# A change to a kernel

A Trainium2 kernel in Tile. Each change is traced through the code before it is run; then its result is given, and at the end why.

## The inputs

From the reference program:

~~~python
D_MODEL = 1024
BATCH = 1
SEQ = 1024
DEPTH = 2
N_MIXERS = 2
N_ATTN_LAYERS = (DEPTH + 1) // 2
N_HGRN_LAYERS = DEPTH // 2
ATTN_HEAD_DIM = 64
ATTN_HEADS = D_MODEL // ATTN_HEAD_DIM
DILATED_PATTERNS = ((128, 1), (512, 4), (2048, 16))
N_GROUPS = len(DILATED_PATTERNS)
ROPE_THETA = 10000.0
HGRN_EXPAND = 128
HGRN_HEADS = D_MODEL // HGRN_EXPAND
HGRN_DK = HGRN_EXPAND
HGRN_DV = D_MODEL // HGRN_HEADS
HGRN_CHUNK = 64
D_FF = 4 * D_MODEL
LN_EPS = 1e-5
RMS_EPS = 1e-6
DEEPNORM_ALPHA = (2 * DEPTH) ** 0.25
DEEPNORM_BETA = (8 * DEPTH) ** -0.25
kernel_name = 'hybrid_dilated_attn_hgrn2_deepnorm'
F32 = jnp.float32
_drawn_inputs = setup_inputs
def setup_inputs(seed: int = 0) -> dict:
    key = jax.random.key(seed)
    ks = jax.random.split(key, 13)
    d_attn_in = N_GROUPS * 3 * ATTN_HEADS * ATTN_HEAD_DIM
    d_attn_out = ATTN_HEADS * ATTN_HEAD_DIM
    d_hgrn_in = 2 * HGRN_HEADS * HGRN_DK + HGRN_HEADS * HGRN_DV
    d_hgrn_out = HGRN_HEADS * HGRN_DV
    nrm = lambda k, shape, scale: jax.random.normal(k, shape, F32) * scale
    return {
        'x': nrm(ks[0], (BATCH, SEQ, D_MODEL), 1.0),
        'attn_w_in': nrm(ks[1], (N_ATTN_LAYERS, D_MODEL, d_attn_in), D_MODEL ** -0.5),
        'attn_w_out': nrm(ks[2], (N_ATTN_LAYERS, d_attn_out, D_MODEL), d_attn_out ** -0.5 * DEEPNORM_BETA),
        'hgrn_w_in': nrm(ks[3], (N_HGRN_LAYERS, D_MODEL, d_hgrn_in), D_MODEL ** -0.5),
        'hgrn_w_out': nrm(ks[4], (N_HGRN_LAYERS, d_hgrn_out, D_MODEL), d_hgrn_out ** -0.5 * DEEPNORM_BETA),
        'hgrn_norm_g': 1.0 + nrm(ks[5], (N_HGRN_LAYERS, d_hgrn_out), 0.02),
        'lb_logits': nrm(ks[6], (DEPTH, HGRN_HEADS * HGRN_DK), 0.1),
        'ln_mix_g': 1.0 + nrm(ks[7], (DEPTH, D_MODEL), 0.02),
        'ln_mix_b': nrm(ks[8], (DEPTH, D_MODEL), 0.02),
        'ln_ffn_g': 1.0 + nrm(ks[9], (DEPTH, D_MODEL), 0.02),
        'ln_ffn_b': nrm(ks[10], (DEPTH, D_MODEL), 0.02),
        'ffn_w_up': nrm(ks[11], (DEPTH, D_MODEL, D_FF), D_MODEL ** -0.5),
        'ffn_w_down': nrm(ks[12], (DEPTH, D_FF, D_MODEL), D_FF ** -0.5 * DEEPNORM_BETA),
    }
def setup_inputs(seed=0):
    import zlib
    import numpy as np
    out = dict(_drawn_inputs(seed))
    spreads = {}
    factors = {'hgrn_norm_g': 60.239, 'lb_logits': 8.0}
    for name, (base, spread) in spreads.items():
        noise = np.random.default_rng([zlib.crc32(name.encode()), seed]).standard_normal(out[name].shape)
        drawn = base * np.exp(spread * noise) if base else spread * noise
        out[name] = __import__('jax').numpy.asarray(drawn.astype(out[name].dtype))
    for name, factor in factors.items():
        out[name] = (out[name] * factor).astype(out[name].dtype)
    return out
~~~

## The kernel

This version passes the check below.

~~~python
import math
from contextlib import ExitStack
import concourse.bass as bass
import concourse.tile as tile
from concourse import mybir
from concourse.masks import make_identity
from concourse._compat import with_exitstack
F32 = mybir.dt.float32
F32R = mybir.dt.float32r
U8 = mybir.dt.uint8
AF = mybir.ActivationFunctionType
ALU = mybir.AluOpType
AX = mybir.AxisListType
P = 128
D = 1024
S = 1024
NK = D // P
HD = 64
NPAIR = 8
DIL = (1, 4, 16)
NG = 3
FF = 4096
NFF = FF // P
ALPHA = 4 ** 0.25
LN_EPS = 1e-5
RMS_EPS = 1e-6
CH = 64
NCH = S // CH
NSLOT = 30
@with_exitstack
def trunk_kernel(
    ctx: ExitStack,
    tc: tile.TileContext,
    x: bass.AP,
    xT: bass.AP,
    w_attn: bass.AP,
    w_attn_out: bass.AP,
    w_hgrn: bass.AP,
    w_hgrn_out: bass.AP,
    hgrn_g: bass.AP,
    lb_logits: bass.AP,
    ln_mix_g: bass.AP,
    ln_mix_b: bass.AP,
    ln_ffn_g: bass.AP,
    ln_ffn_b: bass.AP,
    w_up: bass.AP,
    w_down: bass.AP,
    cos_t: bass.AP,
    sin_t: bass.AP,
    masks: bass.AP,
    cmask: bass.AP,
    smask: bass.AP,
    out: bass.AP,
):
    nc = tc.nc
    cp = ctx.enter_context(tc.tile_pool(name="cp", bufs=1))
    xp = ctx.enter_context(tc.tile_pool(name="xp", bufs=1))
    up = ctx.enter_context(tc.tile_pool(name="up", bufs=NSLOT))
    wp = ctx.enter_context(tc.tile_pool(name="wp", bufs=3))
    sp = ctx.enter_context(tc.tile_pool(name="sp", bufs=4))
    ps = ctx.enter_context(tc.tile_pool(name="ps", bufs=1, space=bass.MemoryType.PSUM))
    dp = ctx.enter_context(tc.tile_pool(name="dp", bufs=1, space=bass.MemoryType.DRAM))
    def U(name, dt=F32):
        return up.tile([P, 1024], dt, name=name, tag="u")
    def bank(tag, name):
        return ps.tile([P, 512], F32, name=name, tag=tag, bufs={"mm": 3, "s": 2, "pt": 2, "o": 1}[tag])
    def small(shape, name, bufs=4):
        return sp.tile(shape, F32, name=name, tag=name, bufs=bufs)
    act = nc.scalar.activation
    nc.scalar.preload_act_table_set("natural_log_exp_and_others")
    ident = cp.tile([P, P], F32, name="ident")
    make_identity(nc, ident)
    eps_ln = cp.tile([P, 1], F32, name="eps_ln")
    nc.gpsimd.memset(eps_ln, LN_EPS)
    eps_rms = cp.tile([P, 1], F32, name="eps_rms")
    nc.gpsimd.memset(eps_rms, RMS_EPS)
    one = cp.tile([P, 1], F32, name="one")
    nc.gpsimd.memset(one, 1.0)
    def split(raw, hi, lo):
        act(hi, raw, AF.Copy)
        nc.vector.tensor_sub(lo, raw, hi.bitcast(F32))
    def w_load(ap, name):
        raw = U(name + "r")
        nc.sync.dma_start(raw, ap)
        hi = U(name + "h", F32R)
        lo = U(name + "l", F32R)
        split(raw, hi, lo)
        return hi, lo
    def new_xT(half, name):
        return (xp.tile([P, NK, 512], F32R, name=f"{name}h{half}", tag=f"xh{half}"),
                xp.tile([P, NK, 512], F32R, name=f"{name}l{half}", tag=f"xl{half}"))
    def proj(w, xs):
        wh = w[0].rearrange("p (k c) -> p k c", c=P)
        wl = w[1].rearrange("p (k c) -> p k c", c=P)
        o = bank("mm", "pmm")
        for k in range(NK):
            nc.tensor.matmul(o, wh[:, k], xs[0][:, k], start=k == 0, stop=False)
            nc.tensor.matmul(o, wh[:, k], xs[1][:, k], start=False, stop=False)
            nc.tensor.matmul(o, wl[:, k], xs[0][:, k], start=False, stop=k == NK - 1)
        return o
    def rows(ps_t, a, w, t, dm, ks, start, stop):
        n = len(ks)
        for i, k in enumerate(ks):
            ah, al = a[k]
            wh, wl = w[k]
            c = slice(dm * 512, dm * 512 + 512)
            nc.tensor.matmul(ps_t, ah(t), wh[:, c], start=start and i == 0, stop=False)
            nc.tensor.matmul(ps_t, ah(t), wl[:, c], start=False, stop=False)
            nc.tensor.matmul(ps_t, al(t), wh[:, c], start=False, stop=stop and i == n - 1)
    def bcast_rows(ap, name):
        t = U(name)
        nc.sync.dma_start(t, ap.rearrange("(o d) -> o d", o=1).broadcast_to([P, D]))
        return t
    def ln_math(z, gB, bB):
        st = small([P, 2, 6], "lnst")
        for i in range(2):
            nc.vector.bn_stats(st[:, i], z[:, i * 512:(i + 1) * 512])
        mv = small([P, 2], "lnmv")
        nc.vector.bn_aggr(mv, st)
        w = small([P, 4], "lnw")
        act(w[:, 0:1], mv[:, 1:2], AF.Ln, bias=eps_ln)
        act(w[:, 1:2], w[:, 0:1], AF.Exp, scale=-0.5)
        r = w[:, 1:2]
        nc.vector.tensor_scalar(w[:, 2:3], mv[:, 1:2], LN_EPS, r, op0=ALU.add, op1=ALU.mult)
        nc.vector.tensor_scalar(w[:, 2:3], w[:, 2:3], r, -0.5, op0=ALU.mult, op1=ALU.mult)
        nc.vector.tensor_scalar(w[:, 3:4], w[:, 2:3], 1.5, r, op0=ALU.add, op1=ALU.mult)
        nb = small([P, 1], "lnnb")
        nc.vector.tensor_scalar(nb, mv[:, 0:1], w[:, 3:4], -1.0, op0=ALU.mult, op1=ALU.mult)
        act(z, z, AF.Identity, bias=nb, scale=w[:, 3:4])
        nc.vector.tensor_mul(z, z, gB)
        nc.gpsimd.tensor_add(z, z, bB)
    def ln_tr(t, z, xs):
        hi, lo = xs[t // 4]
        c = slice((t % 4) * P, (t % 4) * P + P)
        for j in range(2):
            pt = bank("pt", "lnpt")
            for i in range(4):
                k = j * 4 + i
                nc.tensor.transpose(pt[:, i * P:(i + 1) * P], z[:, k * P:(k + 1) * P], ident)
            pv = pt.rearrange("p (k c) -> p k c", c=P)
            act(hi[:, j * 4:j * 4 + 4, c], pv, AF.Copy)
            nc.vector.tensor_sub(lo[:, j * 4:j * 4 + 4, c], pv, hi[:, j * 4:j * 4 + 4, c].bitcast(F32))
    def attention():
        cosT = U("cosT")
        sinT = U("sinT")
        xs = []
        for h in range(2):
            xs.append(new_xT(h, "x"))
        w0 = []
        for h in range(2):
            for kk in range(4):
                raw = U("xraw")
                nc.sync.dma_start(raw, xT[h, :, kk * 1024:(kk + 1) * 1024])
                split(raw.rearrange("p (k c) -> p k c", c=512), xs[h][0][:, kk * 2:kk * 2 + 2],
                      xs[h][1][:, kk * 2:kk * 2 + 2])
                if h == 0 and kk == 0:
                    w0.append(w_load(w_attn[0], "w"))
        nc.sync.dma_start(cosT, cos_t)
        nc.sync.dma_start(sinT, sin_t)
        mask = cp.tile([P, 384], F32, name="mask")
        nc.sync.dma_start(mask, masks)
        ml = cp.tile([P, 2, NG, 256], F32, name="ml")
        nc.gpsimd.memset(ml, 1.0)
        fdram = dp.tile([2 * NPAIR, NG, S], F32, name="fdram")
        mdram = dp.tile([4, 2, NG * 4, S], F32, name="mdram")
        units = [(qd * 2 + pl, g) for qd in range(4) for pl in range(2) for g in range(NG)]
        blocks = []
        for (pr, g) in units:
            for t in range(3):
                blocks.append((g * 3 + t) * NPAIR + pr)
        loaded = {}
        def prefetch(i):
            if i < len(blocks) and i not in loaded:
                loaded[i] = w0[0] if i == 0 else w_load(w_attn[blocks[i]], "w")
        def cls(tl, g):
            d = DIL[g]
            return tl if d == 1 else tl.rearrange("p (r n) -> p n r", r=d)
        def nat(ap, g):
            d = DIL[g]
            return ap if d == 1 else ap.rearrange("p (n r) -> p n r", r=d)
        def rope(e, g, nm):
            rot = U("rot")
            for b4 in range(4):
                o = (b4 ^ 1) * 32
                nc.sync.dma_start(rot[b4 * 32:b4 * 32 + 32, :], e[o:o + 32, :])
            qT = U(nm)
            nc.vector.tensor_mul(cls(qT, g), nat(e, g), nat(cosT, g))
            nc.gpsimd.tensor_mul(rot, rot, sinT)
            nc.vector.tensor_add(cls(qT, g), cls(qT, g), nat(rot, g))
            return qT
        def pieces(pr, g, qT, kT, vT, og, sS):
            hc = g * 4 + (pr % 2) * 2
            st = {}
            def has_prev(b):
                return (g == 0 and b > 0) or (g == 1 and b % 2 == 1)
            def vtrans():
                vn = U("vn")
                for j in range(2):
                    pt = bank("pt", "vpt")
                    for i in range(4):
                        b = j * 4 + i
                        nc.tensor.transpose(pt[:, i * P:(i + 1) * P], vT[:, b * P:(b + 1) * P], ident)
                    nc.vector.tensor_copy(vn[:, j * 512:(j + 1) * 512], pt)
                st["vn"] = vn
            def qk(b0):
                sb = [bank("s", "s").rearrange("p (b k) -> p b k", b=2) for _ in range(2)]
                for j in range(2):
                    b = b0 + j
                    prev = has_prev(b)
                    n = 256 if prev else 128
                    k0 = (b - 1 if prev else b) * P
                    for h in range(2):
                        nc.tensor.matmul(sb[h][:, j, :n], qT[h * HD:(h + 1) * HD, b * P:(b + 1) * P],
                                         kT[h * HD:(h + 1) * HD, k0:k0 + n], start=True, stop=True,
                                         skip_group_check=True)
                for j in range(2):
                    b = b0 + j
                    prev = has_prev(b)
                    n = 256 if prev else 128
                    m = mask[:, 0:256] if prev else (mask[:, 256:384] if g == 2 else mask[:, 128:256])
                    p = wp.tile([P, 2, 256], F32, name="p", tag="p")
                    for h in range(2):
                        nm = sS[:, 0, hc + h, b:b + 1]
                        nc.vector.tensor_tensor_reduce(p[:, h, :n], sb[h][:, j, :n], m, -0.125, 3.0e38,
                                                       op0=ALU.add, op1=ALU.min, accum_out=nm)
                    for h in range(2):
                        act(p[:, h, :n], p[:, h, :n], AF.Exp, bias=sS[:, 0, hc + h, b:b + 1], scale=-1.0,
                            accum_out=sS[:, 1, hc + h, b:b + 1])
                    st["p", b] = p
            def ptr(b):
                p = st.pop(("p", b))
                nb = 2 if has_prev(b) else 1
                pt = bank("pt", "ppt")
                for h in range(2):
                    for i in range(nb):
                        nc.tensor.transpose(pt[:, (h * nb + i) * P:(h * nb + i + 1) * P],
                                            p[:, h, i * P:(i + 1) * P], ident)
                pts = wp.tile([P, 512], F32, name="pts", tag="pts")
                if b % 2:
                    nc.vector.tensor_copy(pts[:, :2 * nb * P], pt[:, :2 * nb * P])
                else:
                    act(pts[:, :2 * nb * P], pt[:, :2 * nb * P], AF.Copy)
                st["pt", b] = pts
            def pv(b):
                if b % 4 == 0:
                    st["o"] = bank("o", "o")
                o = st["o"]
                pts = st.pop(("pt", b))
                nb = 2 if has_prev(b) else 1
                for i in range(nb):
                    kb = b - nb + 1 + i
                    for h in range(2):
                        nc.tensor.matmul(o[h * HD:(h + 1) * HD, (b % 4) * P:(b % 4 + 1) * P],
                                         st["vn"][:, kb * P + h * HD:kb * P + (h + 1) * HD],
                                         pts[:, (h * nb + i) * P:(h * nb + i + 1) * P],
                                         start=i == 0, stop=i == nb - 1, skip_group_check=True)
                if b % 4 == 3:
                    hb = b // 4
                    d = DIL[g]
                    if d == 1:
                        act(og[:, hb * 512:(hb + 1) * 512], o, AF.Copy)
                    else:
                        r = d // 2
                        act(og.rearrange("p (n r) -> p r n", r=d)[:, hb * r:(hb + 1) * r, :],
                            o.rearrange("p (r n) -> p r n", r=r), AF.Copy)
            return [
                [vtrans, lambda: qk(0)],
                [lambda: ptr(0), lambda: ptr(1), lambda: qk(2)],
                [lambda: pv(0), lambda: pv(1), lambda: ptr(2), lambda: ptr(3), lambda: qk(4)],
                [lambda: pv(2), lambda: pv(3), lambda: ptr(4), lambda: ptr(5), lambda: qk(6)],
                [lambda: pv(4), lambda: pv(5), lambda: ptr(6), lambda: ptr(7)],
                [lambda: pv(6), lambda: pv(7)],
            ]
        def combine_tr(qd, sS):
            pt = bank("pt", "mpt")
            for w in range(2):
                nc.tensor.transpose(pt[:96, w * P:(w + 1) * P], sS[:, w].rearrange("p a b -> p (a b)"), ident)
            sr = wp.tile([96, 256], F32, name="sr", tag="p")
            nc.vector.tensor_copy(sr, pt[:96, 0:256])
            for w in range(2):
                nc.sync.dma_start(mdram[qd, w].rearrange("a (b q) -> (a b) q", q=P), sr[:, w * P:(w + 1) * P])
            for g in range(NG):
                d = DIL[g]
                n = 256 // d
                for w in range(2):
                    for i in range(4):
                        dst = ml[32 * i:32 * i + 4, w, g, :]
                        src = mdram[qd, w, g * 4:g * 4 + 4, :]
                        if d == 1:
                            nc.sync.dma_start(dst, src[:, i * 256:(i + 1) * 256])
                        else:
                            nc.sync.dma_start(dst.rearrange("p (r n) -> p r n", r=d),
                                              src.rearrange("p (r n) -> p r n", r=d)[:, :, i * n:(i + 1) * n])
        def combine(qd, ogs, oN):
            def cv(tl, g):
                d = DIL[g]
                return tl if d == 1 else tl.rearrange("p (r n) -> p n r", r=d)
            m = ml[:, 0]
            l = ml[:, 1]
            v = nc.vector
            mn = wp.tile([P, 256], F32, name="mn", tag="p")
            v.tensor_tensor(nat(mn, 1), nat(m[:, 0], 1), cv(m[:, 1], 1), op=ALU.min)
            v.tensor_tensor(nat(mn, 2), nat(mn, 2), cv(m[:, 2], 2), op=ALU.min)
            for g in range(NG):
                v.tensor_sub(cv(m[:, g], g), nat(mn, g), cv(m[:, g], g))
            act(m, m, AF.Exp)
            v.tensor_mul(l, l, m)
            den = wp.tile([P, 256], F32, name="den", tag="p")
            v.tensor_add(nat(den, 1), nat(l[:, 0], 1), cv(l[:, 1], 1))
            v.tensor_add(nat(den, 2), nat(den, 2), cv(l[:, 2], 2))
            v.reciprocal(den, den)
            for g in range(NG):
                v.tensor_mul(nat(l[:, g], g), cv(m[:, g], g), nat(den, g))
            for q in range(4):
                nc.sync.dma_start(fdram[qd * 4:qd * 4 + 4, :, q * 256:(q + 1) * 256], l[32 * q:32 * q + 4])
            for pl in range(2):
                h0 = qd * 4 + pl * 2
                acc = ogs[pl][0]
                for g in range(NG):
                    fb = U("fb")
                    for h in range(2):
                        nc.sync.dma_start(fb[h * HD:(h + 1) * HD, :],
                                          fdram[h0 + h, g:g + 1, :].broadcast_to([HD, S]))
                    eng = nc.gpsimd if g == 1 else nc.vector
                    eng.tensor_mul(ogs[pl][g], ogs[pl][g], fb)
                nc.vector.tensor_add(acc, acc, ogs[pl][2])
                nc.vector.tensor_add(acc, acc, ogs[pl][1])
                oN.append(acc)
        oN = []
        fill = None
        tail = None
        prefetch(0)
        ui = 0
        for qd in range(4):
            sS = small([P, 2, NG * 4, 8], "stats", 2)
            ogs = [[None] * NG for _ in range(2)]
            for pl in range(2):
                pr = qd * 2 + pl
                for g in range(NG):
                    es = []
                    res = []
                    for t in range(3):
                        bi = ui * 3 + t
                        prefetch(bi + 1)
                        w = loaded[bi]
                        e = U("e" if t < 2 else "vT")
                        for h in range(2):
                            o = proj(w, xs[h])
                            if t < 2:
                                act(e[:, h * 512:(h + 1) * 512], o, AF.Copy)
                            else:
                                d = DIL[g]
                                if d == 1:
                                    act(e[:, h * 512:(h + 1) * 512], o, AF.Copy)
                                else:
                                    n = 512 // d
                                    act(e.rearrange("p (r n) -> p n r", r=d)[:, h * n:(h + 1) * n, :],
                                        o.rearrange("p (n r) -> p n r", r=d), AF.Copy)
                            if fill is not None:
                                for f in fill[t * 2 + h]:
                                    f()
                        res.append(rope(e, g, "qT" if t == 0 else "kT") if t < 2 else e)
                        del loaded[bi]
                    if tail is not None:
                        for f in tail:
                            f()
                        tail = None
                    ogs[pl][g] = U("og")
                    fill = pieces(pr, g, *res, ogs[pl][g], sS)
                    ui += 1
            tail = [lambda qd=qd, sS=sS: combine_tr(qd, sS), lambda qd=qd, ogs=ogs: combine(qd, ogs, oN)]
        return oN, fill, tail
    def outproj_ln(w_dram, oN, fill, tail, resid, gB_ap, bB_ap, name):
        a = {}
        w = {}
        xo = [new_xT(h, name + "o") for h in range(2)]
        def split_k(k, h):
            split(oN[k][:, h * 512:(h + 1) * 512], xo[h][0][:, k], xo[h][1][:, k])
        for k in range(NK):
            a[k] = (lambda t, k=k: xo[t // 4][0][:, k, (t % 4) * P:(t % 4) * P + P],
                    lambda t, k=k: xo[t // 4][1][:, k, (t % 4) * P:(t % 4) * P + P])
        for h in range(2):
            for k in range(6):
                if h == 0:
                    w[k] = w_load(w_dram[k], "wo")
                split_k(k, h)
        z = []
        step = 0
        NA = 6
        for t in range(8):
            zt = U("z")
            nc.sync.dma_start(zt, resid(t))
            z.append(zt)
        for t in range(NA):
            for dm in range(2):
                o = bank("mm", "pmm")
                rows(o, a, w, t, dm, range(6), True, True)
                c = slice(dm * 512, dm * 512 + 512)
                nc.vector.scalar_tensor_tensor(z[t][:, c], z[t][:, c], ALPHA, o, op0=ALU.mult, op1=ALU.add)
                if step < len(fill):
                    for f in fill[step]:
                        f()
                step += 1
                if step == len(fill):
                    for f in tail:
                        f()
                    for k in (6, 7):
                        w[k] = w_load(w_dram[k], "wo")
        for h in range(2):
            for k in (6, 7):
                split_k(k, h)
        gB = bcast_rows(gB_ap, "gB")
        bB = bcast_rows(bB_ap, "bB")
        xn = [None, None]
        def tr(t):
            if xn[t // 4] is None:
                xn[t // 4] = new_xT(t // 4, name + "n")
            ln_tr(t, z[t], xn)
        lag = {5: (0, 1), 6: (2, 3), 7: (4, 5)}
        for t in range(8):
            for dm in range(2):
                o = bank("mm", "pmm")
                c = slice(dm * 512, dm * 512 + 512)
                if t < NA:
                    rows(o, a, w, t, dm, (6, 7), True, True)
                    nc.vector.tensor_add(z[t][:, c], o, z[t][:, c])
                else:
                    rows(o, a, w, t, dm, range(8), True, True)
                    nc.vector.scalar_tensor_tensor(z[t][:, c], z[t][:, c], ALPHA, o, op0=ALU.mult, op1=ALU.add)
            ln_math(z[t], gB, bB)
            for u in lag.get(t, ()):
                tr(u)
        xn[1] = xn[1] or new_xT(1, name + "n")
        return z, xn, [lambda: tr(6), lambda: tr(7)]
    def ffn(li, z, xs, late, gB_ap, bB_ap, last):
        wu, wd, hs = {}, {}, {}
        def pre_up(f):
            if f < NFF and f not in wu:
                wu[f] = w_load(w_up[li, f], "wu")
        def pre_down(f):
            if f < NFF and f not in wd:
                wd[f] = w_load(w_down[li, f], "wd")
        def up_evac(f, h, o):
            if h == 0:
                hs[f] = (U("hh", F32R), U("hl", F32R))
            hh, hl = hs[f]
            c = slice(h * 512, (h + 1) * 512)
            r = wp.tile([P, 512], F32, name="r", tag="p")
            act(r, o, AF.Relu)
            nc.gpsimd.tensor_mul(r, r, r)
            act(hh[:, c], r, AF.Copy)
            nc.vector.tensor_sub(hl[:, c], r, hh[:, c].bitcast(F32))
        def up_pair(f0, by_half):
            order = [(f, h) for h in range(2) for f in (f0, f0 + 1)] if by_half else \
                    [(f, h) for f in (f0, f0 + 1) for h in range(2)]
            for f, h in order:
                pre_up(f)
                pre_up(f + 1)
                up_evac(f, h, proj(wu[f], xs[h]))
                if late:
                    late.pop(0)()
            for f in (f0, f0 + 1):
                del wu[f]
        cnt = [0]
        def down(fs, first, done=None):
            a = {}
            for f in fs:
                hh, hl = hs.pop(f)
                a[f] = (lambda t, hh=hh: hh[:, t * P:(t + 1) * P], lambda t, hl=hl: hl[:, t * P:(t + 1) * P])
            w = {f: wd.pop(f) for f in fs}
            for t in range(8):
                for dm in range(2):
                    o = bank("s" if cnt[0] % 2 else "pt", "pdn")
                    cnt[0] += 1
                    rows(o, a, w, t, dm, fs, True, True)
                    c = slice(dm * 512, dm * 512 + 512)
                    if first:
                        nc.vector.scalar_tensor_tensor(z[t][:, c], z[t][:, c], ALPHA, o, op0=ALU.mult, op1=ALU.add)
                    else:
                        nc.vector.tensor_add(z[t][:, c], o, z[t][:, c])
                if done is not None:
                    done(t)
        gB = bB = None
        xn = [None, None]
        def tr(t):
            if xn[t // 4] is None:
                xn[t // 4] = new_xT(t // 4, f"f{li}n")
            ln_tr(t, z[t], xn)
        def done(t):
            ln_math(z[t], gB, bB)
            if last:
                nc.sync.dma_start(out[t * P:(t + 1) * P, :], z[t])
            else:
                nc.sync.dma_start(x3d[t * P:(t + 1) * P, :], z[t])
                if t >= 2:
                    tr(t - 2)
        up_pair(0, True)
        ng = NFF // 2
        for i in range(ng - 2):
            pre_down(2 * i)
            pre_down(2 * i + 1)
            up_pair(2 * i + 2, False)
            down([2 * i, 2 * i + 1], i == 0)
        for f in range(NFF - 4, NFF):
            pre_down(f)
        gB = bcast_rows(gB_ap, "gB")
        bB = bcast_rows(bB_ap, "bB")
        up_pair(NFF - 2, False)
        down(list(range(NFF - 4, NFF)), False, done)
        return xn, [lambda: tr(6), lambda: tr(7)]
    def hgrn_consts():
        lg = cp.tile([P, 2, 8], F32, name="lg")
        nc.sync.dma_start(lg, lb_logits)
        cc = {}
        def c8(name):
            cc[name] = cp.tile([P, 8], F32, name="hc_" + name)
            return cc[name]
        v = nc.vector
        mx = c8("mx")
        v.tensor_tensor(mx, lg[:, 0], lg[:, 1], op=ALU.max)
        e = cp.tile([P, 2, 8], F32, name="hc_e")
        for i in range(2):
            v.tensor_sub(e[:, i], lg[:, i], mx)
        act(e, e, AF.Exp)
        den = c8("den")
        v.tensor_add(den, e[:, 0], e[:, 1])
        v.reciprocal(den, den)
        for i in range(2):
            v.tensor_mul(e[:, i], e[:, i], den)
        lb = c8("lb")
        v.tensor_add(lb, e[:, 0], e[:, 1])
        v.tensor_sub(lb, lb, e[:, 0])
        oml = c8("oml")
        v.tensor_scalar(oml, lb, -1.0, 1.0, op0=ALU.mult, op1=ALU.add)
        def safe_ln(src, name):
            t = c8(name)
            v.tensor_scalar(t, src, 1e-18, None, op0=ALU.max)
            act(t, t, AF.Ln)
            return t
        def cut(t, src, name):
            m = c8(name)
            v.tensor_scalar(m, src, 0.0, None, op0=ALU.is_gt)
            v.tensor_mul(t, t, m)
            v.tensor_scalar(m, m, -1.0, 1e30, op0=ALU.add, op1=ALU.mult)
            v.tensor_add(t, t, m)
        A = safe_ln(lb, "A")
        cut(A, lb, "Am")
        C = safe_ln(oml, "C")
        dd = c8("dd")
        v.tensor_scalar(dd, oml, -1.0, 1.0, op0=ALU.mult, op1=ALU.add)
        iz = c8("iz")
        v.tensor_scalar(iz, dd, 0.0, None, op0=ALU.is_equal)
        v.tensor_scalar(dd, dd, 1e-30, None, op0=ALU.max)
        v.reciprocal(dd, dd)
        v.tensor_mul(dd, dd, lb)
        v.tensor_mul(C, C, dd)
        v.tensor_mul(iz, iz, lb)
        v.tensor_sub(C, C, iz)
        cut(C, oml, "Cm")
        CA = c8("CA")
        v.tensor_sub(CA, C, A)
        g = cp.tile([P, 8], F32, name="hg")
        nc.sync.dma_start(g, hgrn_g)
        cm = cp.tile([P, 512], U8, name="cm")
        cmf = wp.tile([P, 512], F32, name="cmf", tag="p")
        nc.sync.dma_start(cmf, cmask)
        v.tensor_copy(cm, cmf)
        return A, C, CA, g, cm
    def hgrn(xs, late, consts):
        A, C, CA, gT, cm = consts
        aTt = U("aT")
        nc.gpsimd.memset(aTt, 0.0)
        aTs = [aTt[:, 0:512], aTt[:, 512:1024]]
        sm = U("smask")
        nc.sync.dma_start(sm, smask)
        order = [(hd, t) for hd in range(8) for t in (1, 0, 2)]
        loaded = {}
        def prefetch(i):
            if i < len(order) and i not in loaded:
                hd, t = order[i]
                loaded[i] = w_load(w_hgrn[t * 8 + hd], "w")
        def head_pieces(hd, kd, kd2, qd, vT, dec, oNt):
            st = {}
            def trans(src, name):
                d = U(name)
                for j in range(2):
                    pt = bank("pt", "hpt")
                    for i in range(4):
                        b = j * 4 + i
                        nc.tensor.transpose(pt[:, i * P:(i + 1) * P], src[:, b * P:(b + 1) * P], ident)
                    act(d[:, j * 512:(j + 1) * 512], pt, AF.Copy)
                st[name] = d
            def amat(j):
                s = bank("s", "as")
                for i in range(4):
                    t = j * 4 + i
                    nc.tensor.matmul(s[:, i * P:(i + 1) * P], kd[:, t * P:(t + 1) * P], qd[:, t * P:(t + 1) * P],
                                     start=True, stop=True, skip_group_check=True)
                nc.vector.copy_predicated(aTs[j], cm, s)
            def kv(j):
                if j == 0:
                    st["S"] = [U("stA"), U("stB")]
                kb = [bank("s", "kvps") for _ in range(2)]
                cs = [c for c in range(j * 8, j * 8 + 8) if c < NCH - 1]
                for c in cs:
                    r = slice((c % 2) * CH, (c % 2) * CH + CH)
                    t = c // 2
                    nc.tensor.matmul(kb[c % 2][:, (t % 4) * P:(t % 4 + 1) * P], st["k2n"][r, t * P:(t + 1) * P],
                                     st["vn"][r, t * P:(t + 1) * P], start=True, stop=True, skip_group_check=True)
                for c in cs:
                    dst = state(c + 1)
                    kvc = kb[c % 2][:, (c // 2 % 4) * P:(c // 2 % 4 + 1) * P]
                    if c == 0:
                        nc.vector.tensor_copy(dst, kvc)
                    else:
                        nc.vector.scalar_tensor_tensor(dst, state(c), dec[:, c:c + 1], kvc,
                                                       op0=ALU.mult, op1=ALU.add)
            def state(c):
                return st["S"][c // 8][:, (c % 8) * P:(c % 8 + 1) * P]
            def omat(j):
                o = bank("o", "ho")
                for i in range(4):
                    t = j * 4 + i
                    cs = slice(i * P, (i + 1) * P)
                    nc.tensor.matmul(o[:, cs], aTs[j][:, cs], st["vn"][:, t * P:(t + 1) * P],
                                     start=True, stop=False, skip_group_check=True)
                    for c in (2 * t, 2 * t + 1):
                        if c == 0:
                            continue
                        nc.tensor.matmul(o[(c % 2) * CH:(c % 2) * CH + CH, cs], qd[:, c * CH:(c + 1) * CH],
                                         state(c), start=False, stop=c % 2 == 1, skip_group_check=True)
                sq = wp.tile([P, 512], F32, name="sq", tag="p")
                act(sq, o, AF.Square)
                w = small([P, 4, 4], "rms")
                nc.vector.tensor_reduce(w[:, 0], sq.rearrange("p (t e) -> p t e", e=P), axis=AX.X, op=ALU.add)
                nc.vector.tensor_scalar(w[:, 0], w[:, 0], 1.0 / P, RMS_EPS, op0=ALU.mult, op1=ALU.add)
                act(w[:, 1], w[:, 0], AF.Ln)
                act(w[:, 1], w[:, 1], AF.Exp, scale=-0.5)
                nc.vector.tensor_mul(w[:, 2], w[:, 0], w[:, 1])
                nc.vector.tensor_mul(w[:, 2], w[:, 2], w[:, 1])
                nc.vector.tensor_scalar(w[:, 2], w[:, 2], -0.5, 1.5, op0=ALU.mult, op1=ALU.add)
                nc.vector.tensor_mul(w[:, 3], w[:, 2], w[:, 1])
                on = wp.tile([P, 512], F32, name="on", tag="pts")
                nc.vector.tensor_mul(on.rearrange("p (t e) -> p t e", e=P), o.rearrange("p (t e) -> p t e", e=P),
                                     w[:, 3].unsqueeze(2).broadcast_to([P, 4, P]))
                st["on", j] = on
            def otr(j):
                on = st.pop(("on", j))
                pt = bank("pt", "opt")
                for i in range(4):
                    nc.tensor.transpose(pt[:, i * P:(i + 1) * P], on[:, i * P:(i + 1) * P], ident)
                act(oNt[:, j * 512:(j + 1) * 512], pt, AF.Identity, scale=gT[:, hd:hd + 1])
            return [
                [lambda: trans(vT, "vn"), lambda: trans(kd2, "k2n")],
                [lambda: amat(0), lambda: amat(1)],
                [lambda: kv(0)],
                [lambda: kv(1), lambda: omat(0)],
                [lambda: omat(1)],
                [lambda: otr(0)],
                [lambda: otr(1)],
            ]
        oN = []
        pend = []
        prefetch(0)
        n = 0
        for hd in range(8):
            e = {}
            slots = [(t, h) for t in (1, 0, 2) for h in range(2)]
            if hd == 0:
                slots = [(t, h) for h in range(2) for t in (1, 0, 2)]
                for i in range(3):
                    prefetch(i)
            seen = set()
            cur = {}
            for t, h in slots:
                bi = hd * 3 + (1, 0, 2).index(t)
                prefetch(bi)
                prefetch(bi + 1)
                if t not in e:
                    e[t] = U(("qe", "ze", "vTh")[t])
                o = proj(loaded[bi], xs[h])
                act(e[t][:, h * 512:(h + 1) * 512], o, AF.Copy)
                if pend:
                    for f in pend.pop(0):
                        f()
                if late:
                    late.pop(0)()
                if h == 1 and t == 1:
                    z = e[1]
                    a1 = U("a1")
                    act(a1, z, AF.Abs)
                    act(a1, a1, AF.Exp, scale=-1.0)
                    act(a1, a1, AF.Ln, bias=one)
                    ls = U("ls")
                    nc.vector.scalar_tensor_tensor(ls, z, 0.0, a1, op0=ALU.min, op1=ALU.subtract)
                    nc.vector.scalar_tensor_tensor(z, z, 0.0, a1, op0=ALU.max, op1=ALU.add)
                    act(a1, ls, AF.Abs, bias=CA[:, hd:hd + 1])
                    act(a1, a1, AF.Exp, scale=-1.0)
                    act(a1, a1, AF.Ln, bias=one)
                    nc.vector.tensor_scalar(ls, ls, C[:, hd:hd + 1], A[:, hd:hd + 1], op0=ALU.add, op1=ALU.max)
                    nc.vector.tensor_add(ls, ls, a1)
                    nc.vector.tensor_tensor_scan(a1, sm, ls, 0.0, op0=ALU.mult, op1=ALU.add)
                    b = a1
                    bl = b.rearrange("p (c i) -> p c i", i=CH)[:, :, CH - 1:CH]
                    nc.gpsimd.tensor_add(z, z, b)
                    act(ls, z, AF.Exp, bias=C[:, hd:hd + 1], scale=-1.0)
                    zv = z.rearrange("p (c i) -> p c i", i=CH)
                    nc.vector.tensor_tensor(zv, bl.broadcast_to([P, NCH, CH]), zv, op=ALU.subtract)
                    act(z, z, AF.Exp, bias=C[:, hd:hd + 1])
                    dec = small([P, NCH], "dec", 2)
                    act(dec, bl.rearrange("p c i -> p (c i)"), AF.Exp)
                    cur.update(kd=ls, kd2=z, dec=dec, b=b)
                if h == 1 and t == 0:
                    q = e[0]
                    a3 = U("a3")
                    act(a3, q, AF.Abs)
                    act(a3, a3, AF.Exp, scale=-1.0)
                    act(a3, a3, AF.Ln, bias=one)
                    nc.vector.scalar_tensor_tensor(a3, q, 0.0, a3, op0=ALU.min, op1=ALU.subtract)
                    nc.gpsimd.tensor_add(a3, a3, cur["b"])
                    act(a3, a3, AF.Exp)
                    nc.vector.tensor_mul(q, q, a3)
                    cur["qd"] = q
            for i in range(3):
                del loaded[hd * 3 + i]
            oNt = U("oN")
            oN.append(oNt)
            new = head_pieces(hd, cur["kd"], cur["kd2"], cur["qd"], e[2], cur["dec"], oNt)
            pend = [(pend[i] if i < len(pend) else []) + new[i] for i in range(len(new))]
        return oN, pend, []
    x3d = dp.tile([S, D], F32, name="x3d")
    oN, fill, tail = attention()
    z, xs, late = outproj_ln(w_attn_out, oN, fill, tail, lambda t: x[t * P:(t + 1) * P, :],
                             ln_mix_g[0], ln_mix_b[0], "a")
    hc = hgrn_consts()
    xs, late = ffn(0, z, xs, late, ln_ffn_g[0], ln_ffn_b[0], False)
    oN, fill, tail = hgrn(xs, late, hc)
    z, xs, late = outproj_ln(w_hgrn_out, oN, fill, tail, lambda t: x3d[t * P:(t + 1) * P, :],
                             ln_mix_g[1], ln_mix_b[1], "h")
    ffn(1, z, xs, late, ln_ffn_g[1], ln_ffn_b[1], True)
def _constants():
    import numpy as np
    f = np.float32
    half = HD // 2
    inv = (f(10000.0) ** (-np.arange(half, dtype=f) * f(2.0 / HD))).astype(f)
    ang = inv[:, None] * np.arange(S, dtype=f)[None, :]
    c, s = np.cos(ang).astype(f), np.sin(ang).astype(f)
    cos_t = np.concatenate([c, c, c, c], 0)
    sin_t = np.concatenate([-s, s, -s, s], 0)
    qi = np.arange(P)[:, None]
    kj = np.arange(P)[None, :]
    neg = f(-1.0e30)
    prev = np.where(kj >= qi, f(0), neg)
    own = np.where(kj <= qi, f(0), neg)
    pk = np.where((kj <= qi) & (kj // 64 == qi // 64), f(0), neg)
    masks = np.concatenate([prev, own, pk], 1).astype(f)
    cm = ((kj >= qi) & (kj // CH == qi // CH)).astype(f)
    cmask = np.tile(cm, (1, 4))
    sm = np.ones((P, S), f)
    sm[:, ::CH] = 0.0
    return {"cos_t": cos_t, "sin_t": sin_t, "masks": masks, "cmask": cmask, "smask": sm}
def _arrays(inputs):
    import numpy as np
    i = {k: np.asarray(v) for k, v in inputs.items()}
    def cols(w):
        n = w.shape[-1] // P
        return w.reshape(NK, P, n, P).transpose(2, 1, 0, 3).reshape(n, P, NK * P)
    x = i["x"][0]
    xt = x.T.reshape(NK, P, 2, 512).transpose(2, 1, 0, 3).reshape(2, P, NK * 512)
    arr = {
        "x": x,
        "xT": xt,
        "w_attn": cols(i["attn_w_in"][0]),
        "w_attn_out": i["attn_w_out"][0].reshape(NK, P, D),
        "w_hgrn": cols(i["hgrn_w_in"][0]),
        "w_hgrn_out": i["hgrn_w_out"][0].reshape(NK, P, D),
        "hgrn_g": i["hgrn_norm_g"][0].reshape(8, P).T,
        "lb_logits": i["lb_logits"].reshape(2, 8, P).transpose(2, 0, 1),
        "ln_mix_g": i["ln_mix_g"],
        "ln_mix_b": i["ln_mix_b"],
        "ln_ffn_g": i["ln_ffn_g"],
        "ln_ffn_b": i["ln_ffn_b"],
        "w_up": np.stack([cols(i["ffn_w_up"][l]) for l in range(2)]),
        "w_down": i["ffn_w_down"].reshape(2, NFF, P, D),
    }
    arr.update(_constants())
    return {k: np.ascontiguousarray(v) for k, v in arr.items()}
def kernel(**inputs):
    import numpy as np
    import concourse.bacc as _bacc
    import concourse.tile as _tile
    from concourse import mybir as _mybir
    from concourse.bass_utils import run_bass_kernel_spmd as _run
    nc = _bacc.Bacc("TRN2", target_bir_lowering=False, num_devices=1)
    arrays = {f"in_{k}_dram": v for k, v in _arrays(inputs).items()}
    args = [nc.dram_tensor(k, v.shape, _mybir.dt.from_np(v.dtype), kind="ExternalInput").ap()
            for k, v in arrays.items()]
    o = nc.dram_tensor("out_0_dram", (S, D), F32, kind="ExternalOutput").ap()
    with _tile.TileContext(nc) as tc:
        trunk_kernel(tc, *args, o)
    r = _run(nc, [arrays], core_ids=[0])
    return r.results[0]["out_0_dram"].reshape(1, S, D)
~~~

## The check

Each version is built for the chip and then run in the instruction-level simulator with its race detector on. The run must end, and the outputs must be finite and agree with the reference within bounds. A version can fail by a data race, a semaphore race, a deadlock, NaN or inf, wrong values, a read of memory that it has not written, or a refusal by the build. The simulator fills memory that was never written with NaN and refuses most reads of bytes that still belong to an earlier tile. Tile gives a tile its slot at its first write; tiles of one tag take their slots in the order in which the code first writes them, while other ready work may be reordered; a deadlock over slots is found when the kernel is built.

## Change 1, to the kernel above

~~~diff
--- before.py
+++ after.py
@@ -313,7 +313,8 @@
                 v.tensor_mul(nat(l[:, g], g), cv(m[:, g], g), nat(den, g))
             for q in range(4):
                 nc.sync.dma_start(fdram[qd * 4:qd * 4 + 4, :, q * 256:(q + 1) * 256], l[32 * q:32 * q + 4])
-            for pl in range(2):
+        def combine_mul(qd, pl, ogs, oN):
+            if True:
                 h0 = qd * 4 + pl * 2
                 acc = ogs[pl][0]
                 for g in range(NG):
@@ -328,7 +329,7 @@
                 oN.append(acc)
         oN = []
         fill = None
-        tail = None
+        tail = {}
         prefetch(0)
         ui = 0
         for qd in range(4):
@@ -361,14 +362,15 @@
                                     f()
                         res.append(rope(e, g, "qT" if t == 0 else "kT") if t < 2 else e)
                         del loaded[bi]
-                    if tail is not None:
-                        for f in tail:
-                            f()
-                        tail = None
                     ogs[pl][g] = U("og")
                     fill = pieces(pr, g, *res, ogs[pl][g], sS)
+                    for i, f in tail.items():
+                        fill[i].append(f)
+                    tail = {}
                     ui += 1
-            tail = [lambda qd=qd, sS=sS: combine_tr(qd, sS), lambda qd=qd, ogs=ogs: combine(qd, ogs, oN)]
+            tail = {0: lambda qd=qd, sS=sS: combine_tr(qd, sS), 2: lambda qd=qd, ogs=ogs: combine(qd, ogs, oN),
+                    4: lambda qd=qd, ogs=ogs: combine_mul(qd, 0, ogs, oN),
+                    5: lambda qd=qd, ogs=ogs: combine_mul(qd, 1, ogs, oN)}
         return oN, fill, tail
     def outproj_ln(w_dram, oN, fill, tail, resid, gB_ap, bB_ap, name):
         a = {}
@@ -400,10 +402,10 @@
                 if step < len(fill):
                     for f in fill[step]:
                         f()
+                elif step - len(fill) in tail:
+                    tail[step - len(fill)]()
                 step += 1
                 if step == len(fill):
-                    for f in tail:
-                        f()
                     for k in (6, 7):
                         w[k] = w_load(w_dram[k], "wo")
         for h in range(2):
@@ -618,7 +620,7 @@
             def state(c):
                 return st["S"][c // 8][:, (c % 8) * P:(c % 8 + 1) * P]
             def omat(j):
-                o = bank("o", "ho")
+                o = bank("o" if j == 0 else "s", "ho")
                 for i in range(4):
                     t = j * 4 + i
                     cs = slice(i * P, (i + 1) * P)
@@ -654,8 +656,8 @@
                 [lambda: trans(vT, "vn"), lambda: trans(kd2, "k2n")],
                 [lambda: amat(0), lambda: amat(1)],
                 [lambda: kv(0)],
-                [lambda: kv(1), lambda: omat(0)],
-                [lambda: omat(1)],
+                [lambda: kv(1)],
+                [lambda: omat(0), lambda: omat(1)],
                 [lambda: otr(0)],
                 [lambda: otr(1)],
             ]
@@ -727,7 +729,7 @@
             oN.append(oNt)
             new = head_pieces(hd, cur["kd"], cur["kd2"], cur["qd"], e[2], cur["dec"], oNt)
             pend = [(pend[i] if i < len(pend) else []) + new[i] for i in range(len(new))]
-        return oN, pend, []
+        return oN, pend, {}
     x3d = dp.tile([S, D], F32, name="x3d")
     oN, fill, tail = attention()
     z, xs, late = outproj_ln(w_attn_out, oN, fill, tail, lambda t: x[t * P:(t + 1) * P, :],
~~~

### Trace

1. The hunks, in order.
 - Hunk 1 splits `combine`: the `fb`/`ogs` multiplications move into `combine_mul(qd, pl, ogs, oN)`. They use `fdram`, tag `u`, and append to `oN`.
 - Hunk 2 makes `tail` a dict.
 - Hunk 3 stops running the tail after the six projections of the next unit. Its entries go to `fill[0]`, `fill[2]`, `fill[4]` and `fill[5]` of that unit's pieces.
 - Hunk 4 (`outproj_ln`) runs tail entries at `step - len(fill)`. The loads of `w[6]` and `w[7]` stay at `step == len(fill)`.
 - Hunk 5 puts `omat(1)` in PSUM tag `s`.
 - Hunk 6 moves `omat(0)` one piece later.
 - Hunk 7 returns `{}` from `hgrn`.

2. Are the names and arguments of hunk 1 complete? `combine_mul` uses `qd`, `pl`, `ogs`, `oN`, `fdram`, and its own `h0` and `acc`. The lambdas bind `qd` and `ogs`, and `oN` is the local list. `fdram` is written by `combine` at entry 2 and read at entries 4 and 5, all through tracked tiles. The multiplications keep their engines, and the operands are SBUF fp32 as before.

3. When do the entries run in attention? For qd=0 the tail is made after unit 5 and attached to the pieces of unit 6. Those pieces are executed during unit 7: slot 0 runs `vtrans`, `qk(0)`, `combine_tr(0)`; slot 2 `combine(0)`; slots 4 and 5 the multiplications. The pieces of unit 5, the last of qd=0, ran during unit 6, so `stats` and all six `ogs` are written. `fill` has six lists, so indices 0, 2, 4 and 5 exist. The qd=2 tail goes to unit 18 and runs in unit 19, so `oN` has six entries before attention returns.

4. Does the longer life of `stats`, with two buffers, stall? `sS` of qd=0 is last read in unit 7. The next use of its slot is qd=2, whose first write is a piece of unit 12, executed in unit 13. No overlap arises. `ml` has one buffer, but one quad's use ends with `combine`, six units before the next `combine_tr`.

5. Tag `u` in attention, worst quad, unit 19, at t=1.
 - cosT and sinT: 2. `oN` of qd 0 and 1: 4. `ogs` of qd=2: 6. og of unit 18: 1.
 - qT and kT of unit 18: 2. Its vn: 1.
 - Unit 19: qT, e, rot, kT: 4.
 - Current weights: 2. Next weights with raw: 3.
 - The sum is 25. At slot 4, qT and kT of unit 18 have gone and `fb` comes in, so the sum stays below 30.

6. Now `outproj_ln` for the attention, `NSLOT = 30`. The loop has 12 steps, `NA` times two. `fill` has six lists, so steps 0 to 5 run pieces. Step 6 runs `tail[0]`, step 8 `tail[2]`, step 10 `tail[4]`, step 11 `tail[5]`. All four run, and `oN` has eight entries before `split_k(6)` and `split_k(7)`. The values are in order.

7. The slots at the end of step 5 are the next question. `step += 1` makes step 6, and `if step == len(fill):` calls `w_load` for k=6 and 7. That now comes before any tail entry; formerly `for f in tail` came first, and its multiplications let `ogs` go. The live `u` tiles at this point are as follows.
 - `w[0]` to `w[5]`, hi and lo: 12. They are read again for t=3..5 of this loop, and by `rows(o, a, w, t, dm, range(8), ...)` for t=6 and 7.
 - `z`: 8, each first written by `nc.sync.dma_start(zt, resid(t))` before the loop and used to the end.
 - `ogs` of qd=3: six. Each has `eng.tensor_mul(ogs[pl][g], ogs[pl][g], fb)` still to come, at steps 10 and 11.
 - qT, kT, vT and vn of unit 23 have no later reader after `pv(7)` in step 5, so they go. `oN[0]` to `oN[5]` went after their splits. cosT and sinT went with the last rope.
 The sum is 26.

8. `w_load(w_dram[6])` takes raw, hi and lo: 29. After the subtraction raw is released: 28. `w_load(w_dram[7])` takes raw (29) and hi (30). Its lo is first written by `nc.vector.tensor_sub(lo, raw, hi.bitcast(F32))`, which still reads raw, so raw is not free at that moment. lo is the thirty-first tile.

9. Can any of the 30 be freed by something else ready?
 - hi and lo of k=6 and hi of k=7 are read by the second-phase `rows`.
 - The twelve others are read at t=6 and 7 of the second phase. Those matmuls need `mm` banks that come, in tag order, behind those of t=0 to 5, whose groups read the k=7 lo.
 - `z` is needed until after the layer norm.
 - `ogs[pl][1]` and `ogs[pl][2]` are released only after their multiplication with `fb = U("fb")`. `fb` is a `u` tile first written after the k=7 lo, so tag order puts it behind the stalled tile. `ogs[pl][0]` waits longer still, for `split_k(6)` and `split_k(7)`.
 Reordering other ready work does not help, since every release passes through the stuck lo or an `fb` behind it. The cycle is closed.

10. Check of the count against the old order, to see that 30 sufficed there. After step 5 the sum was 26 and the tail ran with `fb` tiles. Two `ogs` per pl were then released, leaving 12 + 8 + 2 = 22 before the loads. The loads peaked at 22 + 2 + 3 = 27. The earlier peak, while the pieces run, is 12 + 8 + 5 written og tiles + qT, kT, vT + vn = 29, so the count agrees with a version that builds.

11. The remaining hunks, briefly. `omat(1)` takes an `s` bank after the two `kb` banks of `kv(1)`, each of which ends with the state updates; the slot comes free without needing `omat`. Every column group opens with a `start=True` matmul over all 128 partitions and finishes before the next group, so clearing the bank's bits, as the Trainium skill's PSUM page describes, harms no open sum. `omat(0)` still follows `kv(1)`, and the states it reads are written by `kv(0)`. For the HGRN call `tail` is `{}`, `fill` has seven lists, and `step - len(fill) in tail` is always false; eight `oN` tiles exist already.

12. Weighing: the one fault is the slot cycle on tag `u` in the first `outproj_ln`, with 31 tiles required against 30. It holds on every schedule, because first writes of one tag keep code order. The forecast is a deadlock over slots, found when the kernel is built.

Verdict before the run: it deadlocks (chance of passing: 4 in 100).

### Result

The version deadlocked.

~~~text
DeadlockException: Deadlock detected!
Tile wol_8925 (needed by I-8927, InstTensorTensor from kernel.py::81) is waiting for a slot of tag 'u' of pool 'up' (bufs=30); all of that tag's slots are held by og_6753, og_7192, og_7541, og_7874, og_8235, og_8578, woh_8585, woh_8593, woh_8601, woh_8609, woh_8617, woh_8625, woh_8918, woh_8924, wol_8586, wol_8594, wol_8602, wol_8610, wol_8618, wol_8626, wol_8919, wor_8922, z_8643, z_8645, z_8647, z_8649, z_8651, z_8653, z_8655, z_8657.
If the tiles on a line above must be live at the same time, raise bufs= for their tag or give some of them another tag.
  line 801, in kernel: with _tile.TileContext(nc) as tc:
~~~

## Trying a fix

Steps 7 to 9 found it: wol_8925, the k=7 lo, is the thirty-first u tile. The thirty holders include six og tiles, eight z and wor_8922. The k=6 and 7 loads must follow both combine_mul calls, which free four og tiles.

~~~diff
--- before.py
+++ after.py
@@ -406,7 +406,6 @@
                     tail[step - len(fill)]()
                 step += 1
-                if step == len(fill):
-                    for k in (6, 7):
-                        w[k] = w_load(w_dram[k], "wo")
+        for k in (6, 7):
+            w[k] = w_load(w_dram[k], "wo")
         for h in range(2):
             for k in (6, 7):
~~~

After the loop the u tiles are 12 weights, 8 z and 2 og, 22 in all; the loads peak at 27. Before that, 26 tiles plus three fb stay within 30. The HGRN call also has 22 before its loads. What remains is a fault that the deadlock hid in the later HGRN part: there omat(0) moves one piece later and omat(1) uses tag s, but the counts leave room and the matmul groups stay closed. Chance of passing: 90 in 100.

The patched version passed the check.

The pass confirms that the deadlock is gone and that no second fault shows, though not on a chip. The patch cures the fault and keeps every hunk's aim. "must follow both combine_mul calls" is too strong: after step 10, 24 tiles are live, the loads peak at 29, and the later `fb` tiles can take turns in two slots. The HGRN call, with an empty `tail`, gives up its earlier loads without needing to.

## Why change 1 failed

The rule comes from the stated check: a slot is given at the first write, in code order within a tag. Work that needs a tile of the tag whose first write comes later in the code therefore cannot free a slot for an earlier tile of that tag. Here the release of the `og` tiles needs `fb`, also of tag `u`. In the kernel before the change, `for f in tail` ran ahead of the loads at `step == len(fill)`, and that order protected them.

On a chip. The build stops while the instructions are being ordered, so no program exists and nothing reaches a chip.

The trace in hindsight. Steps 7 to 9 decided it and hold: the count of 26, 28, 30 and then the thirty-first tile is borne out by the holder list. The recounts in step 6 (tail at steps 6, 8, 10 and 11) and step 10 (29 and 27) agree with the code. The result settles the question of step 9 whether other ready work could free a slot: none did. The patched version keeps the lines that steps 2 to 4 and 11 treat and passed, which supports their conclusions together, not each hunk alone.

To carry over. When a change delays the work that releases tiles of a tag, count that tag's live tiles at each allocation now placed ahead of it, and check whether the releasing work itself first writes a tile of the same tag.
